# A change to a kernel

A Trainium2 kernel in raw Bass. Each change is traced through the code before it is run; then its result is given, and at the end why.

## The inputs

From the reference program:

~~~python
D_MODEL = 1024
BATCH = 1
SEQ = 2048
DEPTH = 1
MEM_LEN = 256
MLA_HEADS = 8
QK_NOPE_DIM = 64
QK_ROPE_DIM = 32
V_HEAD_DIM = 64
Q_LORA_RANK = 256
KV_LORA_RANK = 128
ROPE_THETA = 10000.0
Q_BLOCK = 128
CONV_WIDTH = 512
CONV_KSIZE = 3
XATTN_HEADS = 4
XATTN_HEAD_DIM = 128
N_GROUPS = 8
EXPERTS_PER_GROUP = 8
N_EXPERTS = N_GROUPS * EXPERTS_PER_GROUP
TOP_K_IN_GROUP = 2
EXPERT_FF = 256
DISPATCH_BLOCK = 128
N_BRANCHES = 2
EPS = 1e-6
COL_CQ = Q_LORA_RANK
COL_CKV = COL_CQ + KV_LORA_RANK
COL_KROPE = COL_CKV + QK_ROPE_DIM
COL_CONV = COL_KROPE + 3 * CONV_WIDTH
IN_COLS = COL_CONV + N_BRANCHES * D_MODEL
kernel_name = "hybrid_mla_shortconv_gated_hmoe_block"
~~~

The reference program's inputs, by name, type and shape:

~~~text
x: float32 [1, 2048, 1024]
mem: float32 [1, 256, 1024]
positions: int32 [1, 2048]
g_mix: float32 [1, 1024]
w_in: float32 [1, 1024, 4000]
b_gate: float32 [1, 2048]
g_cq: float32 [1, 256]
w_uq: float32 [1, 256, 768]
g_ckv: float32 [1, 128]
w_ukv: float32 [1, 128, 1024]
conv_w: float32 [1, 3, 512]
w_branch_a: float32 [1, 512, 1024]
w_branch_b: float32 [1, 512, 1024]
w_out: float32 [1, 1024, 1024]
g_xattn: float32 [1, 1024]
g_mem: float32 [1, 1024]
w_q_mem: float32 [1, 1024, 512]
w_kv_mem: float32 [1, 1024, 1024]
w_o_mem: float32 [1, 512, 1024]
g_moe: float32 [1, 1024]
w_router_group: float32 [1, 1024, 8]
b_router_group: float32 [1, 8]
w_router_expert: float32 [1, 1024, 64]
b_router_expert: float32 [1, 64]
w_gate_up: float32 [1, 64, 1024, 512]
w_down: float32 [1, 64, 256, 1024]
g_final: float32 [1024]
~~~

## The kernel

This version passes the check below. Parts that the changes do not touch are left out, as marked.

~~~python
import math
from contextlib import ExitStack
import numpy as np
import concourse.bass as bass
from concourse import mybir
P = 128
D = 1024
KD = D // P
T = 2048
NT = T // P
CH = 512
CM = 256
NC_ = T // CH
# ... lines 14 to 18 left out
XH, XD = 4, 128
# ... lines 20 to 38 left out
V_CONV, V_BG, V_CQ, V_CKV, V_GX, V_END = 0, 12, 28, 30, 31, 39
class Scope:
# ... lines 41 to 44 left out
    def at(self, name, shape, dt, offset):
# ... lines 46 to 48 left out
    def sem(self, name):
        return self.ctx.enter_context(self.nc.semaphore(f"{self.tag}_{name}"))
# ... lines 51 to 65 left out
def front(nc, cst, vec, x, g_mix, w_slabs, pos, w_uq, w_uk, w_uv, gates_d, conv_d, qn_d, qr_d, kn_d, kr_d, v_d,
# ... lines 67 to 71 left out
    NG, TQ, LU = CW // P, CH // P, 18
    TURN_AT, SUMS_AT, ROPE_AT = (2, 4, 6, 8), 9, 13
    UNITS_AT = (15, 16, 18, 19, 20, 21)
    with ExitStack() as ctx:
        s_ = Scope(nc, ctx, "fr")
# ... lines 77 to 82 left out
        xn = s_.sb("xn", [P, 2, D])
# ... lines 84 to 118 left out
        g_in, eps_set, sq_done, rms_done, rcp_done, norm_done, turned, out_hi, out_lo = (s_.sem(n) for n in (
            "g_in", "eps_set", "sq_done", "rms_done", "rcp_done", "norm_done", "turned", "out_hi", "out_lo"))
        w_hi, w_lo, mm_done, evac, y_done, conv_step, angle_step, pos_in, sin_done, signed = (s_.sem(n) for n in (
# ... lines 122 to 136 left out
        def _(sp):
# ... lines 138 to 166 left out
            for q in range(NC_):
                t = slice(q * CH, (q + 1) * CH)
                more = q + 1 < NC_
                for n in range(N):
# ... lines 171 to 178 left out
                    if not more and n in (2, 3):
                        sp.wait_ge(mm_done, N * q)
                        part = w_kv[:, (n - 2) * XH * XD:(n - 1) * XH * XD]
                        sp.dma_start((wk_mem, wv_mem)[n - 2][:], part.rearrange("(k p) n -> p k n", p=P)).then_inc(kv_in, 16)
# ... lines 183 to 201 left out
            sp.wait_ge(r_out, 32 * NC_)
            for e in range(2):
                sp.wait_ge(g_out[e], 16 * GATE * NC_ // 2)
                sp.wait_ge(y_out[e], 16 * NG * NC_ // 2)
                sp.wait_ge(u_out[e], 16 * 3 * NC_ // 2)
        @block.tensor
        def _(pe):
            def turn(ti):
                pe.wait_ge(norm_done, ti + 1)
                pe.wait_ge(out_lo, ti)
                for k in range(KD):
                    mm = nc.tensor.transpose(tp[k // 4][:, k % 4, :], xn[:, ti % 2, k * P:(k + 1) * P], ident)
                mm.then_inc(turned, 1)
# ... lines 215 to 283 left out
        def _(act):
            def high(i):
                if i < N * NC_:
# ... lines 287 to 289 left out
                    nc.scalar.copy(wh[:, i % 2], raw[:, i % 2]).then_inc(w_hi, 1)
            def take(i):
# ... lines 292 to 294 left out
                if n < 3:
                    if q > 0 and n == 0:
                        act.wait_ge(normed, 3 * q)
                    nc.scalar.copy(cq[:, n, :] if n < 2 else ckv[:], src[:]).then_inc(evac, 1)
                elif n == 3:
                    if q > 0:
                        act.wait_ge(k_rot, q)
                    nc.scalar.copy(krt[:], src[0:2 * ROPE, :]).then_inc(evac, 1)
                elif n < LAT + CONV:
# ... lines 304 to 308 left out
                    nc.scalar.copy(bcx[:, j % 2, r, :], src[:]).then_inc(evac, 1)
                else:
# ... lines 311 to 313 left out
                    nc.scalar.activation(gst[:, g % 2, :], src[:], ACT.Sigmoid, bias=vec[:, V_BG + g:V_BG + g + 1]).then_inc(evac, 1)
            def squares(ti):
                sem, n = x_landed(ti)
                act.wait_ge(sem, n)
                nc.scalar.activation(sq[:], x_tile(ti), ACT.Square, accum_out=st[:, ti % 4, 0:1]).then_inc(sq_done, 1)
                act.wait_ge(sq_done, ti + 1)
                nc.scalar.activation(st[:, ti % 4, 1:2], st[:, ti % 4, 0:1], ACT.Sqrt, bias=eps[:], scale=1.0 / D).then_inc(rms_done, 1)
            def split_out(ti):
                Q, tile = ti // TQ, slice(ti % TQ * P, (ti % TQ + 1) * P)
                act.wait_ge(turned, ti + 1)
                if Q >= 2 and ti % TQ == 0:
                    act.wait_ge(mm_done, N * (Q - 1))
                for half in (1, 0):
                    nc.scalar.copy(hh[Q % 2][:, 4 * half:4 * half + 4, tile], tp[half][:]).then_inc(out_hi, 1)
            def memory_out(m):
                act.wait_ge(turned, NT + m + 1)
# ... lines 330 to 355 left out
            act.wait_ge(eps_set, 1)
# ... lines 357 to 393 left out
        def _(dve):
            V = nc.vector
            def low(i):
                if i < N * NC_:
                    dve.wait_ge(w_hi, i + 1)
                    V.tensor_tensor(wl[:, i % 2], raw[:, i % 2], wh[:, i % 2], ALU.subtract).then_inc(w_lo, 1)
            def norm(ti):
                dve.wait_ge(rms_done, ti + 1)
                V.reciprocal(st[:, ti % 4, 2:3], st[:, ti % 4, 1:2]).then_inc(rcp_done, 1)
                dve.wait_ge(rcp_done, ti + 1)
                if ti == NT:
                    dve.wait_ge(g_in, 32)
                if ti >= 2:
                    dve.wait_ge(turned, ti - 1)
                V.scalar_tensor_tensor(xn[:, ti % 2, :], x_tile(ti), st[:, ti % 4, 2:3], gb[:], ALU.mult, ALU.mult).then_inc(norm_done, 1)
            def split_out(ti):
                Q, tile = ti // TQ, slice(ti % TQ * P, (ti % TQ + 1) * P)
                for e, half in enumerate((1, 0)):
                    dve.wait_ge(out_hi, 2 * ti + e + 1)
                    f = slice(4 * half, 4 * half + 4)
                    ins = V.tensor_tensor(hl[Q % 2][:, f, tile], tp[half][:], hh[Q % 2][:, f, tile], ALU.subtract)
                ins.then_inc(out_lo, 1)
# ... lines 416 to 457 left out
            def latent_norm(q, i):
                dve.wait_ge(inverted, 2 * q + i // 2 + 1)
                src = cq[:, i, :] if i < 2 else ckv[:]
                V.scalar_tensor_tensor(cn[:, i, :], src, vec[:, V_CQ + i:V_CQ + i + 1], rs[:, i // 2, :], ALU.mult, ALU.mult).then_inc(normed, 1)
# ... lines 462 to 475 left out
            def rope_sums(q):
# ... lines 477 to 479 left out
                V.tensor_tensor(ra[:], ra[:], rb[:], ALU.add).then_inc(r_done, 1)
            V.memset(eps[:], EPS).then_inc(eps_set, 1)
# ... lines 482 to 527 left out
def attention(nc, cst, qn_d, qr_d, kn_d, kr_d, v_d, o_d, l_d, wk_mem, wv_mem, memT, kmT, vm, kv_in, km_d, vm_d,
# ... lines 529 to 541 left out
    with ExitStack() as ctx:
        s_ = Scope(nc, ctx, "at")
# ... lines 544 to 641 left out
        def _(pe):
# ... lines 643 to 696 left out
            pe.wait_ge(kv_in, 32)
# ... lines 698 to 725 left out
        def _(act):
            def split(h, s, n):
                if n == 0:
                    act.wait_ge(raw_in, 80 * h + 80)
                if n == PIECES - 1:
                    nc.scalar.copy(vh[:, s, :, 0:VD], vraw[:]).then_inc(split_a, 1)
# ... lines 732 to 734 left out
                nc.scalar.copy(d[0:QKD, s, t], r[:, t]).then_inc(split_a, 1)
# ... lines 736 to 739 left out
            for b in range(2):
                act.wait_ge(kv_mm, XH + b + 1)
                nc.scalar.copy(vm[:, b, :], psO[b][:]).then_inc(kv_act, 1)
            def copy_out(h, c):
                act.wait_ge(pv, NU * h + [4, 12, 24, 40][c] + PR)
                act.wait_ge(o_st[c % 2], 64 * h + 32 * (c // 2) + 32)
                nc.scalar.copy(ost[:, c % 2, :], psO[c % 2][0:VA, :]).then_inc(o_out, 1)
            def head(h, s, more, prev):
                for u in range(NU):
# ... lines 749 to 762 left out
                    if not more and u == 34:
                        act.wait_ge(mixer["divided"], 1)
                        nc.scalar.copy(aT[:, 0], ar[:]).then_inc(mixer["in_hi"], 1)
# ... lines 766 to 768 left out
        def _(dve):
# ... lines 770 to 777 left out
            def top(h, s, v):
# ... lines 779 to 791 left out
                V.tensor_tensor(ml[:], psA[b][0:NT, 0:P], mh[:], ALU.subtract).then_inc(a_max, 1)
# ... lines 793 to 799 left out
            for n in range(1, PIECES, 2):
# ... lines 801 to 805 left out
                V.tensor_tensor(d[:, 0, t], r[:, t], x[0:QKD, 0, t], ALU.subtract).then_inc(split_p, 1)
            for v in range(NA):
                top(0, 0, v)
            def head(h, s, more, prev):
                for u in range(NU):
# ... lines 811 to 813 left out
                    if u % 2 == 1:
                        dve.wait_ge(hi, NU * h + u + 1 + RING)
                        V.tensor_tensor(pl[:, r, off:CH], pf[:, r, off:CH], ph[:, r, off:CH], ALU.subtract).then_inc(lo[1], 1)
# ... lines 817 to 828 left out
        def _(pool):
# ... lines 830 to 834 left out
            def split(h, s, n):
                pool.wait_ge(split_a, PIECES * h + n + 1)
                if n < PIECES - 1:
                    t = slice(n % NC_ * CH, (n % NC_ + 1) * CH)
                    d, x, r = ((ql, qh, qraw), (kl, kh, kraw))[n // NC_]
                    G_.tensor_tensor(d[:, s, t], r[:, t], x[0:QKD, s, t], ALU.subtract).then_inc(split_p, 1)
                else:
                    G_.tensor_tensor(vl[:, s, :, 0:VD], vraw[:], vh[:, s, :, 0:VD], ALU.subtract).then_inc(split_p, 1)
            for n in range(0, PIECES, 2):
                split(0, 0, n)
            def head(h, s, more, prev):
                for u in range(NU):
# ... lines 847 to 849 left out
                    if u % 2 == 0:
                        pool.wait_ge(hi, NU * h + u + 1 + RING)
                        G_.tensor_tensor(pl[:, r, off:CH], pf[:, r, off:CH], ph[:, r, off:CH], ALU.subtract).then_inc(lo[0], 1)
                    if more and u in LO_AT:
                        split(h + 1, 1 - s, LO_AT[u])
                    if not more and u == 36:
                        pool.wait_ge(mixer["in_hi"], 1)
                        G_.tensor_tensor(aT[:, 1], ar[:], aT[:, 0], ALU.subtract).then_inc(mixer["a_lo"], 1)
            heads(pool, head)
def mix(nc, o_d, l_d, conv_d, gates_d, x, w_out, x2_d, wb_raw, wa_raw, wo_lo, ar, lr, aT, mixer):
    NM, NQ = T // CM, CM // P
    PARTS = 4 + 4 + KD
    with ExitStack() as ctx:
        s_ = Scope(nc, ctx, "mx")
        wbp, wap = (s_.sb(n, [P, 2, 4, D], F32R) for n in ("wb", "wa"))
        wop = [s_.sb("wo_hi", [P, KD, D], F32R), wo_lo]
# ... lines 866 to 876 left out
        w_hi, w_lo, cv_in, x_in = (s_.sem(n) for n in ("w_hi", "w_lo", "cv_in", "x_in"))
# ... lines 878 to 944 left out
        def _(pe):
# ... lines 946 to 961 left out
            def output(c, first):
                if first:
                    pe.wait_ge(w_lo, PARTS)
                for n in range(2 * NQ):
                    q, hf = n // 2, n % 2
                    pe.wait_ge(o_done, 2 * NQ * c + n + 1)
                    for k in range(KD):
                        if n == 0:
                            pe.wait_ge(m_lo, KD * c + k + 3)
                        for i, (x_, y_) in enumerate(((0, 0), (1, 0), (0, 1))):
                            mm = nc.tensor.matmul(psO[n][:], mT[:, x_, k, q * P:(q + 1) * P], wop[y_][:, k, hf * CH:(hf + 1) * CH],
                                                  start=(k == 0 and i == 0), stop=(k == KD - 1 and i == 2))
                    mm.then_inc(o_mm, 1)
            branches(0, True)
            output(0, True)
            with pe.Fori(1, NM) as c:
                branches(c)
                output(c, False)
        @block.scalar
        def _(act):
            def high(i):
# ... lines 983 to 987 left out
                nc.scalar.copy(hi, stage).then_inc(w_hi, 1)
            def conv_high(c):
                act.wait_ge(cv_in, 16 * c + 16)
                nc.scalar.copy(cT[:, 0], cv[:]).then_inc(in_hi, 1)
            def attention_high(c):
                act.wait_ge(divided, c + 1)
                nc.scalar.copy(aT[:, 0], ar[:]).then_inc(in_hi, 1)
# ... lines 995 to 1001 left out
            def chunk(c, more, first=False):
                for j in range(KD):
# ... lines 1004 to 1006 left out
                    nc.scalar.copy(mT[:, 0, j, :], m2[:, j % 2, 0, :]).then_inc(m_hi, 1)
# ... lines 1008 to 1015 left out
        def _(pool):
            G_ = nc.gpsimd
            def conv_low(c, n):
                pool.wait_ge(in_hi, n)
                G_.tensor_tensor(cT[:, 1], cv[:], cT[:, 0], ALU.subtract).then_inc(c_lo, 1)
            def inputs(c):
                conv_low(c, 2 * c + 1)
                pool.wait_ge(in_hi, 2 * c + 2)
                G_.tensor_tensor(aT[:, 1], ar[:], aT[:, 0], ALU.subtract).then_inc(a_lo, 1)
            pool.sem_inc(m_lo, 2)
            conv_low(0, 2)
            def chunk(c, more):
                for j in range(KD):
                    pool.wait_ge(m_hi, KD * c + j + 1)
                    G_.tensor_tensor(mT[:, 1, j, :], m2[:, j % 2, 0, :], mT[:, 0, j, :], ALU.subtract).then_inc(m_lo, 1)
# ... lines 1031 to 1034 left out
        def _(dve):
# ... lines 1036 to 1043 left out
            def low(i):
                dve.wait_ge(w_hi, i + 1)
# ... lines 1046 to 1048 left out
                V.tensor_tensor(lo, stage, hi, ALU.subtract).then_inc(w_lo, 1)
            for i in range(8):
                low(i)
            def chunk(c, more, first=False):
                for j in range(KD):
# ... lines 1054 to 1060 left out
                    V.tensor_tensor(m2[:, j % 2, 0, :], m2[:, j % 2, 0, :], m2[:, j % 2, 1, :], ALU.add).then_inc(mixed, 1)
# ... lines 1062 to 1067 left out
                for n in range(2 * NQ):
                    q, hf = n // 2, slice(n % 2 * CH, n % 2 * CH + CH)
                    dve.wait_ge(o_mm, 2 * NQ * c + n + 1 + 2 * NQ)
                    V.tensor_tensor(xo[:, q, hf], psO[n][:], xr[:, q, hf], ALU.add).then_inc(o_done, 1)
            chunks_first(dve, chunk)
def cross_attention(nc, cst, vec, kmT, vm, km_d, vm_d, w_q, w_o, g_moe, w_r, b_r, lg, x2_d, x3_d, h_d):
    XS = 1.0 / math.sqrt(XD)
    NR = G + E
    TQ = CH // P
    with ExitStack() as ctx:
        s_ = Scope(nc, ctx, "xa")
        hh = s_.sb("hh", [P, KD, CH], F32R)
        hl = s_.sb("hl", [P, KD, CH], F32R)
        wqh, wql = (s_.sb(n, [P, KD, XH * XD], F32R) for n in ("wqh", "wql"))
        woh, wol = (s_.sb(n, [P, XH, D], F32R) for n in ("woh", "wol"))
        qT = s_.sb("qT", [P, 2, XH, CH])
        pr = s_.sb("pr", [P, 2, 2, MEM])
        pT = s_.sb("pT", [P, XH, 2, CH])
        oh, ol = (s_.sb(n, [P, XH, CH], F32R) for n in ("oh", "ol"))
        xa = s_.sb("xa", [P, 2, D])
        xe = s_.sb("xe", [P, 3, D])
        xn = s_.sb("xn", [P, 2, D])
# ... lines 1090 to 1096 left out
        nm = s_.sb("nm", [P, 8, 2])
        ls = s_.sb("ls", [P, 8, 2])
        tp = [s_.ps(f"tp{i}", [P, 4, P]) for i in range(2)]
        psQ = s_.ps("psQ", [P, CH])
# ... lines 1101 to 1112 stand in the diff
            "q_mm", "q_out", "scored", "maxed", "exped", "rcp", "normed", "p_turned", "flat", "o_mm", "o_hi", "o_lo", "y_mm", "added"))
        ident = cst[:, C_ID:C_ID + P]
        wq_raw = qT[:].rearrange("p s h t -> p (s h t)").rearrange("p (k n) -> p k n", k=KD)
        wo_raw = pT[:].rearrange("p h b t -> p (h b t)").rearrange("p (k n) -> p k n", k=XH)
        order = [("a", i) for i in range(2 * TQ)]
        for c in range(NC_):
            if c + 2 < NC_:
                order += [("a", TQ * (c + 2) + i) for i in range(TQ)]
# ... lines 1121 to 1135 stand in the diff
                if i < 2:
                    sp.wait_ge(turned, at["a", i + 2] + 1)
                if i >= 3:
                    sp.wait_ge(h_normed, i - 2)
                    sp.wait_ge(x_out[i % 3], 16 * (i // 3))
                sp.dma_start(xe[:, i % 3, :], x2_d[i * P:(i + 1) * P, :]).then_inc(e_in[i % 3], 16)
            def store_x(i):
                sp.wait_ge(added, 2 * i + 2)
                sp.dma_start(x3_d[i * P:(i + 1) * P, :], xe[:, i % 3, :]).then_inc(x_out[i % 3], 16)
# ... lines 1145 to 1160 stand in the diff
                if c > 0:
                    store_h(TQ * c - 1)
                for i in range(3):
                    e_rows(TQ * c + i)
                if more:
                    for i in range(4):
                        a_rows(TQ * (c + 2) + i)
# ... lines 1168 to 1181 left out
        def _(pe):
            def turn(kind, i):
                n = at[kind, i]
                pe.wait_ge(tp_free, n)
                if kind == "a":
                    pe.wait_ge(a_normed, i + 1)
                    src = a_tile(i)
                else:
                    pe.wait_ge(h_normed, i + 1)
                    src = xn[:, i % 2, :]
                for k in range(KD):
                    mm = nc.tensor.transpose(tp[k // 4][:, k % 4, :], src[:, k * P:(k + 1) * P], ident)
                mm.then_inc(turned, 1)
            def logits(i):
                pe.wait_ge(f_act, i + 1)
                pe.wait_ge(f_dve, i + 1)
                if i == 0:
                    pe.wait_ge(c_in, 48)
                for k in range(KD):
                    mm = nc.tensor.matmul(tp[0][:, 0, 0:NR], h3[:, k, :], wr[:, k, :], start=(k == 0), stop=(k == KD - 1))
                mm.then_inc(l_mm, 1)
            def queries(c, h, ks):
                if ks[0] == 0:
# ... lines 1205 to 1214 stand in the diff
                    mm.then_inc(q_mm, 1)
            def score(c, u):
                if 8 * c + u >= 2:
                    pe.wait_ge(exped, 16 * c + 2 * u - 2)
                if u < 2:
                    pe.wait_ge(q_out, XH * c + 2 * u + 2)
                    if c == 0:
                        pe.wait_ge(kv_in, 32)
# ... lines 1223 to 1233 left out
            def values(c, h):
                if h >= 2:
                    pe.wait_ge(o_lo, XH * c + h - 1)
                elif c > 0:
                    pe.wait_ge(added, 8 * c + h - 1)
                for b in range(2):
                    mm = nc.tensor.matmul(psO[h % 2][:], vm[:, b, h * XD:(h + 1) * XD], pT[:, h, b, :], start=(b == 0), stop=(b == 1))
                mm.then_inc(o_mm, 1)
            def output(c, g):
                q, hf = g // 2, g % 2
# ... lines 1244 to 1250 stand in the diff
                    for j, (o_, w) in enumerate(((oh, woh), (ol, woh), (oh, wol))):
# ... lines 1252 to 1276 stand in the diff
                if more:
                    turn("a", TQ * (c + 2))
                pe.wait_ge(flat, 8 * c + 8)
                for h in range(XH):
# ... lines 1281 to 1294 stand in the diff
        @block.scalar
        def _(act):
            def squares(kind, i):
                n = at[kind, i]
                if kind == "a":
                    sem, v = a_landed(i)
                    act.wait_ge(sem, v)
                    src = a_tile(i)
                else:
                    act.wait_ge(added, 2 * i + 2)
                    src = xe[:, i % 3, :]
                if n >= 4:
                    act.wait_ge(rcp_done, n - 3)
                nc.scalar.activation(sq[:], src, ACT.Square, accum_out=st[:, n % 4, 0:1]).then_inc(sq_done, 1)
                act.wait_ge(sq_done, n + 1)
                nc.scalar.activation(st[:, n % 4, 1:2], st[:, n % 4, 0:1], ACT.Sqrt, bias=eps[:], scale=1.0 / D).then_inc(rms_done, 1)
            def split_out(i):
                tile = slice(i % TQ * P, (i % TQ + 1) * P)
                act.wait_ge(turned, at["a", i] + 1)
                if i % TQ == 0 and i > 0:
# ... lines 1315 to 1320 stand in the diff
                    act.wait_ge(l_mm, i)
                nc.scalar.copy(h3[:, 0:4, :], tp[0][:]).then_inc(f_act, 1)
            def take_q(c, h):
                act.wait_ge(q_mm, XH * c + h + 1)
# ... lines 1325 to 1331 stand in the diff
                if 8 * c + u >= 2:
                    act.wait_ge(p_turned, 8 * c + u - 1)
                for e in range(2):
                    nc.scalar.activation(pr[:, u % 2, e, :], psS[u % 2][:, e, :], ACT.Exp, bias=nm[:, u, e:e + 1],
                                         accum_out=ls[:, u, e:e + 1]).then_inc(exped, 1)
            def take_o(c, h):
                act.wait_ge(o_mm, XH * c + h + 1)
# ... lines 1339 to 1371 stand in the diff
                if nxt:
                    take_q(c + 1, XH - 1)
                if more:
                    split_out(TQ * (c + 2))
                for h in range(XH):
                    take_o(c, h)
                if more:
                    split_out(TQ * (c + 2) + 1)
                    squares("a", TQ * (c + 2) + 2)
                for g in range(8):
                    if more and g in (0, 2):
# ... lines 1383 to 1392 stand in the diff
            V = nc.vector
            def norm(kind, i):
                n = at[kind, i]
                dve.wait_ge(rms_done, n + 1)
                r = st[:, n % 4, 2:3]
                V.reciprocal(r, st[:, n % 4, 1:2]).then_inc(rcp_done, 1)
                dve.wait_ge(rcp_done, n + 1)
                if kind == "a":
                    V.tensor_scalar(a_tile(i), a_tile(i), r, None, ALU.mult).then_inc(a_normed, 1)
                    return
                if i >= 2:
                    dve.wait_ge(h_out[i % 2], 16 * (i // 2))
# ... lines 1405 to 1410 stand in the diff
                for e, half in enumerate((1, 0)):
                    dve.wait_ge(a_hi, 2 * i + e + 1)
                    f = slice(4 * half, 4 * half + 4)
                    ins = V.tensor_tensor(hl[:, f, tile], tp[half][:], hh[:, f, tile], ALU.subtract)
# ... lines 1415 to 1420 stand in the diff
                    dve.wait_ge(l_mm, i)
                V.tensor_copy(h3[:, 4:8, :], tp[1][:]).then_inc(f_dve, 1)
            def take_logits(i):
                dve.wait_ge(l_mm, i + 1)
                V.tensor_tensor(lg[:, i, :], tp[0][:, 0, 0:NR], br[:], ALU.add).then_inc(tp_free, 1)
# ... lines 1426 to 1432 left out
                V.tensor_tensor(pr[:, u % 2, :, :], pr[:, u % 2, :, :], ls[:, u, :].unsqueeze(2).broadcast_to([P, 2, MEM]), ALU.mult).then_inc(normed, 1)
            def flatten(c, u):
                dve.wait_ge(p_turned, 8 * c + u + 1)
# ... lines 1436 to 1442 stand in the diff
                dve.wait_ge(o_hi, XH * c + h + 1)
                V.tensor_tensor(ol[:, h, :], psO[h % 2][:], oh[:, h, :], ALU.subtract).then_inc(o_lo, 1)
            def add(c, g):
                i = TQ * c + g // 2
                if g % 2 == 0:
                    dve.wait_ge(e_in[i % 3], 16 * (i // 3 + 1))
# ... lines 1449 to 1476 stand in the diff
                for u in range(8):
                    if u + 1 < 8:
                        top(c, u + 1)
# ... lines 1480 to 1494 stand in the diff
                if more:
                    split_out(TQ * (c + 2))
                for h in range(XH):
                    low_o(c, h)
# ... lines 1499 to 1516 stand in the diff
            take_f(f)
            take_logits(f)
def route(nc, cst, lg, wts, tab, rows, meta, load_first_experts):
    with ExitStack() as ctx:
        s_ = Scope(nc, ctx, "rt")
# ... lines 1522 to 1576 left out
        def _(dve):
# ... lines 1578 to 1585 left out
            link(V.tensor_scalar(slot[:, 0, :], cst[:, C_IOTA:C_IOTA + NT], float(2 * P), 1.0, ALU.mult, ALU.add))
            link(V.scalar_tensor_tensor(slot[:, 0, :], cst[:, C_ROW:C_ROW + 1].broadcast_to([P, NT]), 2.0, slot[:, 0, :], ALU.mult, ALU.add))
            link(V.tensor_scalar(slot[:, 1, :], slot[:, 0, :], 1.0, None, ALU.add))
# ... lines 1589 to 1592 left out
            def pick(vals, mx, out):
                link(V.tensor_tensor(eq[:], vals, bc(mx, S8), ALU.is_equal))
                link(V.scalar_tensor_tensor(eq[:], eq[:], -64.0, iota8, ALU.mult, ALU.add))
                link(V.tensor_reduce(ci[:], eq[:], AX, ALU.min))
                link(V.tensor_scalar(ci[:], ci[:], 64.0, None, ALU.add))
# ... lines 1598 to 1600 left out
            link(V.tensor_tensor(pg[:], gl, bc(gm[:, :, 0:1], S8), ALU.subtract))
# ... lines 1602 to 1607 left out
            link(V.tensor_reduce(ing[:], big[:].rearrange("p t (g e) -> p t e g", g=G), AX, ALU.add))
            link(V.tensor_reduce(gm[:, :, 1:2], ing[:], AX, ALU.max))
            pick(ing[:], gm[:, :, 1:2], oh[:, 0])
            link(V.scalar_tensor_tensor(ing[:], oh[:, 0], NEG, ing[:], ALU.mult, ALU.add))
            link(V.tensor_reduce(gm[:, :, 2:3], ing[:], AX, ALU.max))
            pick(ing[:], gm[:, :, 2:3], oh[:, 1])
            link(V.tensor_tensor(gm[:, :, 2:3], gm[:, :, 2:3], gm[:, :, 1:2], ALU.subtract))
# ... lines 1615 to 1618 left out
            link(V.tensor_tensor(mb[:], asg[:, 0], asg[:, 1], ALU.add))
            link(V.memset(cp[:, 0, :], 0.0))
            for i in range(NT):
                link(V.tensor_tensor(cp[:, i + 1, :], cp[:, i, :], mb[:, i, :], ALU.add))
            dve.sem_inc(ready, 1)
            dve.wait_ge(ex, 2)
            link(V.tensor_reduce(gm[:, :, 3:4], pg[:], AX, ALU.add))
            link(V.tensor_scalar(gm[:, :, 4:5], gm[:, :, 2:3], 1.0, None, ALU.add))
# ... lines 1627 to 1630 left out
            link(V.tensor_scalar(cnti[:], psK[:, 0:E], 127.0, None, ALU.add))
            link(V.tensor_scalar(cnti[:], cnti[:], 7, None, ALU.arith_shift_right))
            link(V.tensor_copy(cnt[:, 0, :], cnti[:]))
            link(V.tensor_scalar(cnt[:, 0, :], cnt[:, 0, :], 1.0, 0.0, ALU.subtract, ALU.max))
            link(V.tensor_copy(cnt[:, 1, :], cnt[:, 0, :]))
            for d in range(6):
                a, b, w = 1 + d % 2, 2 - d % 2, 1 << d
                link(V.tensor_copy(cnt[:, b, 0:w], cnt[:, a, 0:w]))
                link(V.tensor_tensor(cnt[:, b, w:], cnt[:, a, w:], cnt[:, a, 0:E - w], ALU.add))
            link(V.tensor_tensor(cnt[:, 3, :], cnt[:, 1, :], cnt[:, 0, :], ALU.subtract))
            link(V.tensor_scalar(cnt[:, 3, :], cnt[:, 3, :], float(E - 1), float(P), ALU.add, ALU.mult))
            link(V.tensor_tensor(cnt[:, 3, :], cnt[:, 3, :], cst[:, C_E128:C_E128 + E], ALU.subtract))
            for q in range(2):
# ... lines 1644 to 1647 left out
                link(V.tensor_tensor(D_[:, sl, :], D_[:, sl, :], rk, ALU.add))
            link(V.tensor_tensor(D_[:], D_[:], cst[:, C_E128:C_E128 + E].unsqueeze(1).broadcast_to([P, NT, E]), ALU.add))
            for a in range(2):
                link(V.tensor_tensor(big[:], asg[:, a], D_[:], ALU.mult))
                link(V.tensor_reduce(df[:, a, :].unsqueeze(2), big[:], AX, ALU.add))
# ... lines 1653 to 1655 left out
            link(V.scalar_tensor_tensor(df[:], df2[:], -float(P), df[:], ALU.mult, ALU.add))
# ... lines 1657 to 1666 left out
            link(V.tensor_reduce(mf[0:32, 0:1], cmp, AX, ALU.add))
# ... lines 1668 to 1672 left out
            link(V.scalar_tensor_tensor(tab[:], psT[:, 0:NB], -1.0, tf[:, 0, :], ALU.add, ALU.add))
# ... lines 1674 to 1676 left out
def experts(nc, cst, h_d, x3_d, w_exp, y_d, tab, rows, meta, raw, r_in, x3_in):
    with ExitStack() as ctx:
        s_ = Scope(nc, ctx, "ex")
# ... lines 1680 to 1699 left out
        ixd, turned, x_hi, x_lo, w_hi, w_lo, used, up, sig, gt, hid, hturn, hcopy, down, ya, yv = (s_.sem(n) for n in (
            "ixd", "turned", "x_hi", "x_lo", "w_hi", "w_lo", "used", "up", "sig", "gt", "hid", "hturn", "hcopy", "down", "ya", "yv"))
# ... lines 1702 to 1747 left out
        def _(pool):
            def gather(b, s, first=False):
                if not first:
                    pool.wait_ge(turned, b - 1)
                nc.gpsimd.tensor_copy(ix[:, s:s + 1], rows[:, bass.ds(b, 1)]).then_inc(ixd, 1)
                pool.wait_ge(ixd, b + 1)
                nc.gpsimd.tensor_tensor(idle[:], idle[:], idle[:], ALU.add)
                nc.gpsimd.indirect_dma_start(xg[:, s, :], None, h_d, bass.IndirectOffsetOnAxis(ap=ix[:, s:s + 1].bitcast(U32), axis=0),
                                             bounds_check=T - 1, oob_is_err=False).then_inc(x_in[s], 16)
            def scatter(b, s):
# ... lines 1758 to 1761 left out
                nc.gpsimd.tensor_tensor(idle[:], idle[:], idle[:], ALU.add)
# ... lines 1763 to 1775 left out
            def more(b):
                pool.wait_ge(turned, b)
# ... lines 1778 to 1781 left out
        def _(pe):
            def turn(b, s, nx, first=False):
                pe.wait_ge(x_in[s], nx)
                if not first:
                    pe.wait_ge(x_lo, 2 * b)
                for k in range(KD):
                    mm = nc.tensor.transpose(psX[k // 4][:, k % 4, :], xg[:, s, k * P:(k + 1) * P], ident)
                mm.then_inc(turned, 1)
# ... lines 1790 to 1836 left out
        def _(act):
            def weights_high(e, s, r, nw, free=None):
                for i in range(2):
# ... lines 1840 to 1842 left out
                    nc.scalar.copy(gh[:, s, i], raw[:, r, i, :].rearrange("p (k n) -> p k n", k=KD // 2)).then_inc(w_hi, 1)
            def take_x(b, s, first=False):
                act.wait_ge(turned, b + 1)
                for i in range(2):
                    if not first:
                        act.wait_ge(used, 2 * b - 2)
                    nc.scalar.copy(xh[:, s, 4 * i:4 * i + 4, :], psX[i][:]).then_inc(x_hi, 1)
# ... lines 1850 to 1852 left out
            def take_h(b, s):
                act.wait_ge(hturn, b + 1)
                nc.scalar.copy(hT[:, s], psH[:]).then_inc(hcopy, 1)
            def take_y(b, s, n):
# ... lines 1857 to 1859 left out
                nc.scalar.copy(y[:, s, 0:CH], psY[0][:]).then_inc(ya, 1)
# ... lines 1861 to 1892 left out
        def _(dve):
            V = nc.vector
            def weights_low(e, s, r):
                for i in range(2):
                    dve.wait_ge(w_hi, 2 * e + i + 1)
                    V.tensor_tensor(gl[:, s, i], raw[:, r, i, :].rearrange("p (k n) -> p k n", k=KD // 2), gh[:, s, i], ALU.subtract).then_inc(w_lo, 1)
            def take_x(b, s):
                for i in range(2):
                    dve.wait_ge(x_hi, 2 * b + i + 1)
                    V.tensor_tensor(xl[:, s, 4 * i:4 * i + 4, :], psX[i][:], xh[:, s, 4 * i:4 * i + 4, :], ALU.subtract).then_inc(x_lo, 1)
# ... lines 1903 to 1935 left out
def combine(nc, raw, x3_in, y_d, wts, g, out):
    R = 6
    with ExitStack() as ctx:
        s_ = Scope(nc, ctx, "cb")
# ... lines 1940 to 1947 left out
        g_in, eps_set, first_added, added, sq_done, rms_done, rcp_done, done = (s_.sem(n) for n in (
# ... lines 1949 to 1973 left out
        def _(dve):
            V = nc.vector
            V.memset(eps[:], EPS).then_inc(eps_set, 1)
            def add(i):
                if i % 2 == 0:
                    dve.wait_ge(x3_in[i // 2], 16)
                dve.wait_ge(y_in[i % R], 16 * (i // R + 1))
                V.scalar_tensor_tensor(x_tile(i), ys[:, i % R, 0, :], wts[:, i, 0:1], x_tile(i), ALU.mult, ALU.add).then_inc(first_added, 1)
                dve.wait_ge(first_added, i + 1)
                V.scalar_tensor_tensor(x_tile(i), ys[:, i % R, 1, :], wts[:, i, 1:2], x_tile(i), ALU.mult, ALU.add).then_inc(added, 1)
            def norm(i):
                dve.wait_ge(rms_done, i + 1)
                V.reciprocal(st[:, i % 2, 2:3], st[:, i % 2, 1:2]).then_inc(rcp_done, 1)
                dve.wait_ge(rcp_done, i + 1)
                if i >= 3:
                    dve.wait_ge(stored[i % 3], 16 * (i // 3))
                if i == 0:
                    dve.wait_ge(g_in, 16)
                V.scalar_tensor_tensor(yo[:, i % 3, :], x_tile(i), st[:, i % 2, 2:3], gb[:], ALU.mult, ALU.mult).then_inc(done, 1)
# ... lines 1993 to 1998 left out
        def _(act):
            act.wait_ge(eps_set, 1)
# ... lines 2001 to 2007 left out
def program(nc, a, out):
# ... lines 2009 to 2020 left out
    with ExitStack() as outer:
        g_ = Scope(nc, outer, "all")
        cst = g_.sb("cst", [P, C_END])
        vec = g_.sb("vec", [P, V_END])
        c_in = g_.sem("c_in")
        with nc.Block() as block:
            @block.sync
            def _(sp):
                sp.dma_start(cst[:], a["consts"]).then_inc(c_in, 16)
                sp.dma_start(vec[:], a["vecs"]).then_inc(c_in, 16)
                sp.wait_ge(c_in, 32)
        with ExitStack() as early:
            e_ = Scope(nc, early, "ea")
            at = -(-nc.sbuf_base // 32) * 32
            e_.sb("both", [P, 2, KD, CH])
            wb_raw, wa_raw = (e_.at(n, [P, 4, D], F32, at + 4 * KD * CH * i) for i, n in enumerate(("wb", "wa")))
            wo_lo = e_.at("wo_lo", [P, KD, D], F32R, at)
            hh0, hl0 = (e_.at(n, [P, KD, CH], F32R, at + 4 * KD * CH * i) for i, n in enumerate(("hh0", "hl0")))
            wk_mem, wv_mem = (e_.at(n, [P, KD, XH * XD], F32, at + 4 * KD * CH * i) for i, n in enumerate(("wk", "wv")))
            at = -(-nc.sbuf_base // 32) * 32
# ... lines 2041 to 2043 left out
            kv_in = e_.sem("kv_in")
            front(nc, cst, vec, x, a["g_mix"], a["w_slabs"], a["positions"], a["w_uq"], a["w_uk"], a["w_uv"], gates_d, conv_d, qn_d, qr_d, kn_d, kr_d, v_d,
                  a["mem"], a["g_mem"], a["w_kv_mem"], hh0, hl0, wk_mem, wv_mem, memT, kv_in)
            at = -(-nc.sbuf_base // 32) * 32
# ... lines 2048 to 2131 left out
~~~

## The check

Each version is built for the chip and then run in the instruction-level simulator with its race detector on. The run must end, and the outputs must be finite and agree with the reference within bounds. A version can fail by a data race, a semaphore race, a deadlock, NaN or inf, wrong values, a read of memory that it has not written, or a refusal by the build. The simulator fills memory that was never written with NaN and refuses most reads of bytes that still belong to an earlier tile. The race detector takes semaphore waits and drains, with what follows from them, as order. Queue order serves between TensorE's matmuls and transposes, except in the row-tile case below; on another engine it does not order a compute instruction's write after an earlier compute instruction's read, whatever the distance. It also counts as data races, when nothing orders them, two engines on one PSUM bank and 32-partition quadrant, reads included; two matmuls from different row tiles of one tiling mode into one bank and quadrant; and two Pool instructions in which different Q7 cores both read or both write the same 16 partitions, the cores being counted from each operand's start partition. A wait on an engine's compute instruction covers its earlier compute instructions. Most reads of SBUF or PSUM bytes last written under another tensor's name are refused, padding included.

## Change 1, to the kernel above

~~~diff
--- before.py
+++ after.py
@@ -1101,12 +1101,13 @@
         psS = [s_.ps(f"psS{i}", [P, 2, MEM]) for i in range(2)]
         psP = s_.ps("psP", [P, 2, 2, P])
         psO = [s_.ps(f"psO{i}", [P, CH]) for i in range(2)]
-        a_in = [s_.sem(f"a_in{i}") for i in range(4)]
+        a_in = [s_.sem(f"a_in{i}") for i in range(6)]
         e_in = [s_.sem(f"e_in{i}") for i in range(3)]
         x_out = [s_.sem(f"x_out{i}") for i in range(3)]
         h_out = [s_.sem(f"h_out{i}") for i in range(2)]
-        kv_in, wq_in, wo_in, c_in, eps_set, wq_scaled, w_hi, wq_lo, wo_lo = (s_.sem(n) for n in (
-            "kv_in", "wq_in", "wo_in", "c_in", "eps_set", "wq_scaled", "w_hi", "wq_lo", "wo_lo"))
+        wq_in = [s_.sem(f"wq_in{j}") for j in range(4)]
+        kv_in, wo_in, c_in, eps_set, wq_hi, wo_hi, wq_lo, wo_lo = (s_.sem(n) for n in (
+            "kv_in", "wo_in", "c_in", "eps_set", "wq_hi", "wo_hi", "wq_lo", "wo_lo"))
         sq_done, rms_done, rcp_done, a_normed, h_normed, turned, a_hi, a_lo, f_act, f_dve, l_mm, tp_free = (s_.sem(n) for n in (
             "sq_done", "rms_done", "rcp_done", "a_normed", "h_normed", "turned", "a_hi", "a_lo", "f_act", "f_dve", "l_mm", "tp_free"))
         q_mm, q_out, scored, maxed, exped, rcp, normed, p_turned, flat, o_mm, o_hi, o_lo, y_mm, added = (s_.sem(n) for n in (
@@ -1121,15 +1122,18 @@
             order += [("f", TQ * c + i) for i in range(TQ)]
         at = {e: n for n, e in enumerate(order)}
         def a_tile(i):
-            return xa[:, i % 2, :] if i not in (2, 3) else xe[:, i - 2, :]
+            home = xe if i in (2, 3) else xn if i in (6, 7) else xa
+            return home[:, i % 2, :]
         def a_landed(i):
-            return (a_in[i], 16) if i < 4 else (a_in[i % 2], 16 * (2 + (i - 4) // 2))
+            if i in (6, 7):
+                return a_in[i - 2], 16
+            return (a_in[i], 16) if i < 4 else (a_in[i % 2], 16 * (2 + (i - 4) // 2 - (i > 7)))
         block = ctx.enter_context(nc.Block())
         @block.sync
         def _(sp):
             def a_rows(i):
-                if i >= 4:
-                    sp.wait_ge(turned, at["a", i - 2 if i > 5 else i - 4] + 1)
+                if i >= 4 and i not in (6, 7):
+                    sp.wait_ge(turned, at["a", i - 2 if i > 9 else i - 4] + 1)
                 sem, _n = a_landed(i)
                 sp.dma_start(a_tile(i), x2_d[i * P:(i + 1) * P, :]).then_inc(sem, 16)
             def e_rows(i):
@@ -1145,16 +1149,25 @@
             def store_h(i):
                 sp.wait_ge(h_normed, i + 1)
                 sp.dma_start(h_d[i * P:(i + 1) * P, :], xn[:, i % 2, :]).then_inc(h_out[i % 2], 16)
-            for i in range(4):
-                a_rows(i)
-            sp.dma_start(wq_raw, w_q.rearrange("(k p) n -> p k n", p=P)).then_inc(wq_in, 16)
+            def query_weights(j):
+                sp.dma_start(wq_raw[:, 2 * j:2 * j + 2, :], w_q[2 * j * P:2 * (j + 1) * P, :].rearrange("(k p) n -> p k n", p=P)).then_inc(wq_in[j], 16)
+            a_rows(0)
+            a_rows(1)
+            query_weights(0)
+            a_rows(2)
+            query_weights(1)
+            a_rows(3)
+            query_weights(2)
+            query_weights(3)
+            a_rows(6)
+            a_rows(7)
             sp.dma_start(wo_raw, w_o.rearrange("(k p) n -> p k n", p=P)).then_inc(wo_in, 16)
             sp.dma_start(kmT[:].rearrange("p h m -> p (h m)"), km_d).then_inc(kv_in, 16)
             sp.dma_start(vm[:].rearrange("p b n -> p (b n)"), vm_d).then_inc(kv_in, 16)
             sp.dma_start(gb[:], g_moe.broadcast_to([P, D])).then_inc(c_in, 16)
             sp.dma_start(wr[:], w_r.rearrange("(k p) n -> p k n", p=P)).then_inc(c_in, 16)
             sp.dma_start(br[:], b_r.broadcast_to([P, NR])).then_inc(c_in, 16)
-            for i in range(4, 8):
+            for i in (4, 5):
                 a_rows(i)
             for c in range(NC_):
                 more = c + 2 < NC_
@@ -1205,10 +1218,10 @@
                     pe.wait_ge(q_out, XH * c + h)
                     if h == 0:
                         pe.wait_ge(a_lo, TQ * c + TQ)
-                        if c == 0:
-                            pe.wait_ge(wq_lo, 1)
                 n = slice(h * XD, (h + 1) * XD)
                 for k in ks:
+                    if c == 0 and h == 0:
+                        pe.wait_ge(wq_lo, k + 1)
                     for j, (w, x_) in enumerate(((wqh, hh), (wql, hh), (wqh, hl))):
                         mm = nc.tensor.matmul(psQ[:], w[:, k, n], x_[:, k, :], start=(k == 0 and j == 0), stop=(k == KD - 1 and j == 2))
                 if ks[-1] == KD - 1:
@@ -1244,7 +1257,7 @@
                 if g == 0:
                     pe.wait_ge(o_lo, XH * c + XH)
                     if c == 0:
-                        pe.wait_ge(wo_lo, 1)
+                        pe.wait_ge(wo_lo, XH)
                 if g >= 2:
                     pe.wait_ge(added, 8 * c + g - 1)
                 for k in range(XH):
@@ -1252,25 +1265,38 @@
                         mm = nc.tensor.matmul(psO[g % 2][:], o_[:, k, q * P:(q + 1) * P], w[:, k, hf * CH:(hf + 1) * CH],
                                               start=(k == 0 and j == 0), stop=(k == XH - 1 and j == 2))
                 mm.then_inc(y_mm, 1)
+            def output_and_logits(c, g):
+                output(c, g)
+                if g in (3, 5, 7):
+                    turn("f", TQ * c + (g - 3) // 2)
+                if g in (4, 6):
+                    logits(TQ * c + (g - 4) // 2)
+            def rest(c, n):
+                if n == 0:
+                    logits(TQ * c + 2)
+                if n == 1:
+                    turn("f", TQ * c + 3)
+                if n == 2:
+                    logits(TQ * c + 3)
             for i in range(TQ):
                 turn("a", i)
             for h in range(XH):
                 queries(0, h, range(KD))
-            for i in range(TQ, 2 * TQ):
-                turn("a", i)
             for c in range(NC_):
                 nxt, more = c + 1 < NC_, c + 2 < NC_
                 score(c, 0)
                 score(c, 1)
                 for u in range(8):
-                    if nxt:
+                    if c == 0 and u < TQ:
+                        turn("a", TQ + u)
+                    elif c == 0:
+                        queries(1, u - TQ, range(KD))
+                    elif nxt:
                         queries(c + 1, u // 2, range(u % 2 * KD // 2, u % 2 * KD // 2 + KD // 2))
-                    if c > 0 and u == 0:
-                        logits(TQ * c - 2)
-                    if c > 0 and u == 1:
-                        turn("f", TQ * c - 1)
-                    if c > 0 and u == 2:
-                        logits(TQ * c - 1)
+                    if not nxt:
+                        output_and_logits(c - 1, u)
+                    elif c > 0:
+                        rest(c - 1, u)
                     turn_p(c, u)
                     if u + 2 < 8:
                         score(c, u + 2)
@@ -1281,14 +1307,12 @@
                     values(c, h)
                 if more:
                     turn("a", TQ * (c + 2) + 1)
-                for g in range(8):
-                    output(c, g)
+                for g in range(8 if c + 2 != NC_ else 0):
+                    if not nxt:
+                        rest(c - 1, g)
+                    output_and_logits(c, g)
                     if more and g in (0, 2):
                         turn("a", TQ * (c + 2) + 2 + g // 2)
-                    if g in (3, 5, 7):
-                        turn("f", TQ * c + (g - 3) // 2)
-                    if g in (4, 6):
-                        logits(TQ * c + (g - 4) // 2)
             logits(NT - 2)
             turn("f", NT - 1)
             logits(NT - 1)
@@ -1315,6 +1339,12 @@
                     act.wait_ge(q_mm, XH * (i // TQ))
                 for half in (1, 0):
                     nc.scalar.copy(hh[:, 4 * half:4 * half + 4, tile], tp[half][:]).then_inc(a_hi, 1)
+            def query_high(k):
+                act.wait_ge(wq_in[k // 2], 16)
+                nc.scalar.mul(wqh[:, k, :], wq_raw[:, k, :], vec[:, V_GX + k:V_GX + k + 1]).then_inc(wq_hi, 1)
+            def output_high(k):
+                act.wait_ge(wo_in, 16)
+                nc.scalar.copy(woh[:, k, :], wo_raw[:, k, :]).then_inc(wo_hi, 1)
             def take_f(i):
                 act.wait_ge(turned, at["f", i] + 1)
                 if i > 0:
@@ -1325,7 +1355,7 @@
                 if c >= 2 and h == 0:
                     act.wait_ge(scored, 8 * c - 8)
                 if c < 2 and h == 0:
-                    act.wait_ge(wq_lo, 1)
+                    act.wait_ge(wq_lo, KD)
                 nc.scalar.mul(qT[:, c % 2, h, :], psQ[:], XS).then_inc(q_out, 1)
             def exps(c, u):
                 act.wait_ge(maxed, 8 * c + u + 1)
@@ -1339,33 +1369,40 @@
                 if h == 0 and c > 0:
                     act.wait_ge(y_mm, 8 * c)
                 nc.scalar.copy(oh[:, h, :], psO[h % 2][:]).then_inc(o_hi, 1)
+            def squares_and_take(c, g):
+                if g % 2 == 1:
+                    squares("f", TQ * c + g // 2)
+                if g in (3, 5, 7):
+                    take_f(TQ * c + (g - 3) // 2)
             act.wait_ge(eps_set, 1)
             squares("a", 0)
             squares("a", 1)
-            squares("a", 2)
             split_out(0)
-            squares("a", 3)
-            act.wait_ge(wq_scaled, KD)
-            nc.scalar.copy(wqh[:], wq_raw).then_inc(w_hi, 1)
+            for k in range(2):
+                query_high(k)
             for i in range(1, TQ):
+                if i + 1 < TQ:
+                    squares("a", i + 1)
                 split_out(i)
-            act.wait_ge(wo_in, 16)
-            nc.scalar.copy(woh[:], wo_raw).then_inc(w_hi, 1)
-            squares("a", 4)
-            squares("a", 5)
+                for k in range(2 * i, 2 * i + 2):
+                    query_high(k)
             for h in range(XH):
+                output_high(h)
+                squares("a", TQ + h)
                 take_q(0, h)
-            for i in range(TQ, 2 * TQ):
-                if i + 2 < 2 * TQ:
-                    squares("a", i + 2)
-                split_out(i)
             for c in range(NC_):
                 nxt, more = c + 1 < NC_, c + 2 < NC_
                 for u in range(8):
                     exps(c, u)
-                    if nxt and u % 2 == 0 and u > 0:
+                    if c == 0 and u < TQ:
+                        split_out(TQ + u)
+                    elif c == 0 and u > TQ:
+                        take_q(1, u - TQ - 1)
+                    elif c > 0 and nxt and u % 2 == 0 and u > 0:
                         take_q(c + 1, u // 2 - 1)
-                    if c > 0 and u == 1:
+                    if not nxt:
+                        squares_and_take(c - 1, u)
+                    elif c > 0 and u == 1:
                         take_f(TQ * c - 1)
                     if more and u in (5, 6):
                         squares("a", TQ * (c + 2) + u - 5)
@@ -1383,10 +1420,11 @@
                         split_out(TQ * (c + 2) + 2 + g // 2)
                     if more and g == 0:
                         squares("a", TQ * (c + 2) + 3)
-                    if g % 2 == 1:
-                        squares("f", TQ * c + g // 2)
-                    if g in (3, 5, 7):
-                        take_f(TQ * c + (g - 3) // 2)
+                    if c + 2 == NC_:
+                        break
+                    if not nxt and g == 1:
+                        take_f(TQ * c - 1)
+                    squares_and_take(c, g)
             take_f(NT - 1)
         @block.vector
         def _(dve):
@@ -1405,6 +1443,8 @@
                     dve.wait_ge(turned, at["f", i - 2] + 1)
                 if i == 0:
                     dve.wait_ge(c_in, 48)
+                if i < 2:
+                    dve.wait_ge(turned, at["a", 6 + i] + 1)
                 V.scalar_tensor_tensor(xn[:, i % 2, :], xe[:, i % 3, :], r, gb[:], ALU.mult, ALU.mult).then_inc(h_normed, 1)
             def split_out(i):
                 tile = slice(i % TQ * P, (i % TQ + 1) * P)
@@ -1415,6 +1455,12 @@
                 ins.then_inc(a_lo, 1)
                 dve.wait_ge(a_lo, i + 1)
                 dve.sem_inc(tp_free, 1)
+            def query_low(k):
+                dve.wait_ge(wq_hi, k + 1)
+                V.scalar_tensor_tensor(wql[:, k, :], wq_raw[:, k, :], vec[:, V_GX + k:V_GX + k + 1], wqh[:, k, :], ALU.mult, ALU.subtract).then_inc(wq_lo, 1)
+            def output_low(k):
+                dve.wait_ge(wo_hi, k + 1)
+                V.tensor_tensor(wol[:, k, :], wo_raw[:, k, :], woh[:, k, :], ALU.subtract).then_inc(wo_lo, 1)
             def take_f(i):
                 dve.wait_ge(turned, at["f", i] + 1)
                 if i > 0:
@@ -1436,7 +1482,7 @@
                 if u == 0 and c > 0:
                     dve.wait_ge(o_mm, XH * c)
                 if u == 0 and c == 0:
-                    dve.wait_ge(wo_lo, 1)
+                    dve.wait_ge(wo_lo, XH)
                 h = 2 * (u % 2)
                 V.tensor_copy(pT[:, h:h + 2, :, u // 2 * P:u // 2 * P + P], psP[:]).then_inc(flat, 1)
             def low_o(c, h):
@@ -1449,28 +1495,42 @@
                 hf = slice(g % 2 * CH, g % 2 * CH + CH)
                 dve.wait_ge(y_mm, 8 * c + g + 1)
                 V.tensor_tensor(xe[:, i % 3, hf], psO[g % 2][:], xe[:, i % 3, hf], ALU.add).then_inc(added, 1)
+            def add_and_norm(c, g, more=False):
+                add(c, g)
+                if g in (2, 4, 6):
+                    norm("f", TQ * c + (g - 2) // 2)
+                if more and g in (0, 2):
+                    split_out(TQ * (c + 2) + 2 + g // 2)
+                if more and g == 1:
+                    norm("a", TQ * (c + 2) + 3)
+                if g in (3, 5, 7):
+                    take_f(TQ * c + (g - 3) // 2)
+                if g in (4, 6):
+                    take_logits(TQ * c + (g - 4) // 2)
+            def rest(c, n):
+                f = TQ * c + 3
+                if n == 0:
+                    take_logits(f - 1)
+                    norm("f", f)
+                if n == 1:
+                    take_f(f)
+                if n == 2:
+                    take_logits(f)
             V.memset(eps[:], EPS).then_inc(eps_set, 1)
             norm("a", 0)
             norm("a", 1)
-            norm("a", 2)
             split_out(0)
-            dve.wait_ge(wq_in, 16)
-            for k in range(KD):
-                V.tensor_scalar(wq_raw[:, k, :], wq_raw[:, k, :], vec[:, V_GX + k:V_GX + k + 1], None, ALU.mult).then_inc(wq_scaled, 1)
-            norm("a", 3)
-            split_out(1)
-            split_out(2)
-            dve.wait_ge(w_hi, 1)
-            V.tensor_tensor(wql[:], wq_raw, wqh[:], ALU.subtract).then_inc(wq_lo, 1)
-            split_out(3)
-            norm("a", 4)
-            norm("a", 5)
-            dve.wait_ge(w_hi, 2)
-            V.tensor_tensor(wol[:], wo_raw, woh[:], ALU.subtract).then_inc(wo_lo, 1)
-            for i in range(TQ, 2 * TQ):
+            for k in range(2):
+                query_low(k)
+            for i in range(1, TQ):
+                if i + 1 < TQ:
+                    norm("a", i + 1)
                 split_out(i)
-                if i + 2 < 2 * TQ:
-                    norm("a", i + 2)
+                for k in range(2 * i, 2 * i + 2):
+                    query_low(k)
+            for h in range(XH):
+                output_low(h)
+                norm("a", TQ + h)
             for c in range(NC_):
                 nxt, more = c + 1 < NC_, c + 2 < NC_
                 top(c, 0)
@@ -1480,15 +1540,12 @@
                     divide(c, u)
                     if u >= 1:
                         flatten(c, u - 1)
-                    if c > 0:
-                        f = TQ * c - 1
-                        if u == 0:
-                            take_logits(f - 1)
-                            norm("f", f)
-                        if u == 1:
-                            take_f(f)
-                        if u == 2:
-                            take_logits(f)
+                    if c == 0 and u < TQ:
+                        split_out(TQ + u)
+                    if not nxt:
+                        add_and_norm(c - 1, u)
+                    elif c > 0:
+                        rest(c - 1, u)
                     if more and u in (5, 6):
                         norm("a", TQ * (c + 2) + u - 5)
                 flatten(c, 7)
@@ -1499,18 +1556,10 @@
                 if more:
                     split_out(TQ * (c + 2) + 1)
                     norm("a", TQ * (c + 2) + 2)
-                for g in range(8):
-                    add(c, g)
-                    if g in (2, 4, 6):
-                        norm("f", TQ * c + (g - 2) // 2)
-                    if more and g in (0, 2):
-                        split_out(TQ * (c + 2) + 2 + g // 2)
-                    if more and g == 1:
-                        norm("a", TQ * (c + 2) + 3)
-                    if g in (3, 5, 7):
-                        take_f(TQ * c + (g - 3) // 2)
-                    if g in (4, 6):
-                        take_logits(TQ * c + (g - 4) // 2)
+                for g in range(8 if c + 2 != NC_ else 0):
+                    if not nxt:
+                        rest(c - 1, g)
+                    add_and_norm(c, g, more)
             f = NT - 1
             take_logits(f - 1)
             norm("f", f)
~~~

### Trace

1. Hunks in order, with NC_=4, TQ=4, KD=8, XH=4.
 - Semaphores: `a_in` grows from 4 to 6, `wq_in` becomes four, and `wq_scaled`/`w_hi` give way to `wq_hi`/`wo_hi` (five more in total).
 - `a_tile`/`a_landed`/`a_rows`: rows 6 and 7 live in `xn`.
 - Sync queue: query weights arrive in four pieces, and the order is new.
 - PE: per-k `wq_lo` wait; `wo_lo` target XH; `output_and_logits` and `rest`; turns a4..a7 and `queries(1,·)` move into c=0's u loop; the output of c=2 moves into c=3's u loop.
 - ACT: `query_high`, `output_high`, `squares_and_take`, matching reorder.
 - DVE: `norm` waits for a6/a7; `query_low`, `output_low`, `add_and_norm`, `rest`, matching reorder.

2. Row semaphores. Do the counts match? `a_in[0]` takes rows 0,4,8,10,12,14. The formula gives 16, then 32 for row 4, 16*(2+2-1)=48 for row 8, 64 for 10, 80 for 12, 96 for 14. `a_in[1]` is alike. Rows 6 and 7 use `a_in[4]` and `a_in[5]` at 16. Each count is met by one set of increments.

3. Row slots. Row 4 into `xa[0]` waits turned a0; row 8 takes `i-4`=4, the last holder of `xa[0]`; row 9 takes a5; row 10 takes a8. Rows 6 and 7 are the first writers of `xn[0]`, `xn[1]` in this block and wait for nothing. The later writer is `norm("f",0/1)`, which now has `dve.wait_ge(turned, at["a", 6 + i] + 1)`. Rows 2 and 3 keep `xe[0]`, `xe[1]`, freed for `e_rows(0/1)` by `turned, at["a", i + 2] + 1`. No slot is overwritten early.

4. Query weights. `query_high(k)` waits `wq_in[k // 2]` at 16, writes `wqh[:, k]`, and increments `wq_hi`. `query_low(k)` waits `wq_hi` k+1 and writes `wql[:, k]` from the raw slice, the gain column and `wqh`; the product minus its rounded part is the same split as before. PE waits `wq_lo` k+1 at c=0, h=0 for each k, so both halves are present; heads 1 to 3 follow k=7.
 `wq_raw` is the storage of `qT`. Is it overwritten while read? `take_q(0,0)` waits `wq_lo` KD=8, which follows all eight ACT and DVE reads. The operands are SBUF tiles starting at partition 0 plus a [P,1] scalar. An ACTIVATE's scale may be a per-partition pointer by the Trainium skill's ScalarE page; how `nc.scalar.mul` encodes a tensor scalar is not printed.

5. Output weights. `wo_raw` is `pT`'s storage. `flatten(0,0)` waits `wo_lo` XH=4, after the four `output_low`, each after its `wo_hi`. `output(0,0)` waits the same 4.

6. Start-up deadlock? Sync issues a0, a1, weights, a2, a3, a6, a7, `wo`, constants without a wait, then a4 on turned a0. ACT runs squares 0,1, split 0, high 0,1, then squares 2, split 1, high 2,3, and so on; DVE mirrors it. Then ACT does `output_high(h)`, `squares("a",4+h)`, `take_q(0,h)`, and DVE does `output_low(h)`, `norm("a",4+h)`. `queries(0,0)` needs `wq_lo` 8 and `a_lo` 4, both earlier in DVE's stream. Squares n=4..7 wait `rcp_done` 1..4. The streams advance.

7. c=0, u loop. At u=0 PE turns a4 (`a_normed` 5, `tp_free` 4, both met), then `turn_p(0,0)`, `score(0,2)`. ACT does `exps(0,0)` then `split_out(4)`, which waits `q_mm` 4, so `hh` is free; DVE's `hl` write follows `a_hi`. DVE does `divide` before `split_out(4)`, so `turn_p` gets its input. u=1: a5 waits `tp_free` 5, given at u=0. u=4: `queries(1,0)` waits `a_lo` 8 (split 7 at u=3) and `q_out` 4. u=5: `queries(1,1)` waits `q_out` 5 from `take_q(1,0)`, placed after `exps(0,5)`; that needs score 5 (PE u=3) and `p_turned` 4 (PE u=3). u=7 takes head 2, and `take_q(1,3)` follows the loop. `squares("a",8)` at u=5 needs row 8, freed by turned a4 at u=0. `split_out(8)` waits `q_mm` 8, after chunk 1's queries.

8. Order tables. `at` gives a0..7, a8..11, f0..3, a12..15, f4..7, f8..11, f12..15. PE turns f7 in c=2's `rest(1,1)`, f8 to f10 at u=3,5,7 of c=3, f11 in the c=3 tail at g=1, f12 at g=3. Norms and squares follow the same sequence, so the cumulative counts `rms_done`, `rcp_done`, `turned`, `tp_free` stay aligned. `take_f(7)` runs once, at c=2 u=1; `take_f(11)` once, at tail g=1.

9. Deferred output and `psO`. `values(2,h)` at h=0,1 waits `added` 15, 16, available after chunk 1. `output(2,0)` waits `o_lo` 12, covering all readers of `psO` by ACT and DVE. `output(2,g)` for g>=2 waits `added` 16+g-1. `values(3,0)` and `values(3,1)` wait `added` 23 and 24, the adds of g=6 (`psO[0]`) and g=7 (`psO[1]`). `oh` is rewritten only after `y_mm` 24. No bank is shared by two engines unordered.

10. Does the c=3 loop lock up? Trip 1: ACT `exps(3,1)`, then `squares("f",8)` waiting `added` 18, from DVE's trip 1 after `divide(1)`. Trip 2: DVE `norm("f",8)`. Trip 3: PE turns f8, then `turn_p(3,3)`; DVE's `divide(3)` precedes its add, and `top(3,4)` needs only PE trip 2. ACT and DVE take f8. Trip 4: `logits(8)`, then `take_logits(8)` on DVE. Trip 5: f9 waits `tp_free` 25, given. Trip 7: ACT's `squares("f",11)` waits `added` 24 from add g=7, and f10 is taken. None waits on its own later work.

11. Tail of c=3. PE `logits(10)` has f10's copies; DVE `rest(2,0)` takes it and runs `norm("f",11)`, giving `h_normed` 12 before `add(3,0)`. Sync passes `store_h(11)` and then `e_rows(12)`, which `add(3,0)` needs. g=1 turns f11 and ACT and DVE take it; g=2 logits 11. `squares("f",12)` at g=1 waits `added` 26, after adds 0 and 1. The middle of sync's chunk body is left out; the relative order of adds, norms and stores it serves is unchanged. At c=2, ACT breaks at g=0 and the PE and DVE ranges are empty, consistently.

12. `tp` and `h3`: `logits` writes `tp[0]` only after `f_act` and `f_dve`, and the next turn waits `tp_free`. `take_f(8)` waits `l_mm` 8, from c=2's u=2.

13. Weighing: no step leaves a fault. The riskiest new access is rows 6 and 7 in `xn`, closed by `dve.wait_ge(turned, at["a", 6 + i] + 1)`; next is the deferred output in `psO`, closed by `added` 23/24 and `o_lo` 12. Remaining doubt lies in the unseen sync lines and the tensor scalar of `nc.scalar.mul`. The forecast is that the version passes.

Verdict before the run: it passes the check (chance of passing: 86 in 100).

### Result

The version passed the check. It also gave the right result on a Trainium2 chip.

## Why change 1 passed

A near version failed with a semaphore race:

~~~text
SemaphoreRace: Activation (I-14208) waits for semaphore $199 xa_a_in2 >= 16, which can be met by SP (I-12389) (incremented it to 16) and also by SP (I-12394) (incremented it to 32): on hardware the wait may pass after either.
~~~

From that version to this one:

~~~diff
--- before.py
+++ after.py
@@ -1102,5 +1102,5 @@
         psP = s_.ps("psP", [P, 2, 2, P])
         psO = [s_.ps(f"psO{i}", [P, CH]) for i in range(2)]
-        a_in = [s_.sem(f"a_in{i}") for i in range(4)]
+        a_in = [s_.sem(f"a_in{i}") for i in range(6)]
         e_in = [s_.sem(f"e_in{i}") for i in range(3)]
         x_out = [s_.sem(f"x_out{i}") for i in range(3)]
@@ -1126,5 +1126,7 @@
             return home[:, i % 2, :]
         def a_landed(i):
-            return (a_in[i % 4], 16 * (i // 4 + 1)) if i < 8 else (a_in[i % 2], 16 * (3 + (i - 8) // 2))
+            if i in (6, 7):
+                return a_in[i - 2], 16
+            return (a_in[i], 16) if i < 4 else (a_in[i % 2], 16 * (2 + (i - 4) // 2 - (i > 7)))
         block = ctx.enter_context(nc.Block())
         @block.sync
@@ -1306,7 +1308,5 @@
                 if more:
                     turn("a", TQ * (c + 2) + 1)
-                for g in range(8):
-                    if c + 2 == NC_:
-                        break
+                for g in range(8 if c + 2 != NC_ else 0):
                     if not nxt:
                         rest(c - 1, g)
@@ -1399,5 +1399,5 @@
                     elif c == 0 and u > TQ:
                         take_q(1, u - TQ - 1)
-                    elif nxt and u % 2 == 0 and u > 0:
+                    elif c > 0 and nxt and u % 2 == 0 and u > 0:
                         take_q(c + 1, u // 2 - 1)
                     if not nxt:
@@ -1557,7 +1557,5 @@
                     split_out(TQ * (c + 2) + 1)
                     norm("a", TQ * (c + 2) + 2)
-                for g in range(8):
-                    if c + 2 == NC_:
-                        break
+                for g in range(8 if c + 2 != NC_ else 0):
                     if not nxt:
                         rest(c - 1, g)
~~~

The easiest place to break is the early load of rows 6 and 7. `a_rows(6)` and `a_rows(7)` follow the query weights on the sync queue, and `if i >= 4 and i not in (6, 7):` leaves them without a wait. They can be in flight together with rows 2 and 3.

In the near version, `a_in[i % 4]` put rows 2 and 6 on one semaphore, with targets 16 and 32. The message says the wait on `xa_a_in2 >= 16` can be met by either of two SP increments. Only rows 2 and 6 use `a_in[2]` there, so these are their loads, and ScalarE could have read row 2 too soon. The rule is in the message. The Trainium skill's DMA page agrees: two DMAs in flight on one semaphore can fill each other's count.

Here `return a_in[i - 2], 16`, with six semaphores, gives rows 6 and 7 their own. The `- (i > 7)` term drops the later targets to match. Rows 4, 5 and 8 upward share `a_in[0]` and `a_in[1]`, but each is issued after a `turned` wait that follows the previous row's use.

The bytes of `xn` are kept by `dve.wait_ge(turned, at["a", 6 + i] + 1)`.

The near version's `elif nxt and u % 2 == 0 and u > 0` would also have run `take_q(1, 1)` at c=0, u=4, before head 0, and would likely have locked up; not run.

The trace in hindsight. The forecast was right. Step 2 decided it: the targets recount to 16, 32, 48, 64, 80, 96 for `a_in[0]`, and 16 each for rows 6 and 7. One detail of step 1 is false: `queries(1,·)` does not move into c=0's u loop, since it already ran there, in halves over all eight trips; only its trips changed, and the verdict does not rest on it. Step 2's "Each count is met by one set of increments" does not follow from counts alone, since the near version's targets were consistent too. It needs the `turned` waits that step 3 lists, and the separate semaphores for the two unwaited rows.

Step 13 ranked the bytes in `xn` as riskiest and missed that semaphore reuse was the sharper risk. Step 7's head order recounts correctly: `take_q(1,0)` at u=5, head 2 at u=7.

Step 11 rested partly on left-out sync lines, and step 4 left the tensor scalar of `nc.scalar.mul` open; the pass in the simulator and the right result on the chip settle both for this version.

To carry over. When a load is moved ahead so that it no longer waits for an earlier load's consumer, check whether the two share a completion semaphore; correct cumulative targets do not keep the lower wait from being met by the later load.
